# A change to a kernel

A Trainium2 kernel in raw Bass. Each change is traced through the code before it is run; then its result is given, and at the end why.

## The inputs

From the reference program:

~~~python
D_MODEL = 1024
BATCH = 1
SEQ = 256
DEPTH = 2
GRID_W = 64
CTX_LEN = 256
HEAD_DIM = 64
N_BRANCH = 4
BRANCH_W = 256
A_WIDTH = 256
NA_HEADS = 4
NA_WIN_R = 8
NA_WIN_C = 16
GQA_Q_HEADS = 4
GQA_KV_HEADS = 2
GQA_GROUP = GQA_Q_HEADS // GQA_KV_HEADS
Q_BLOCK = 128
ROPE_THETA = 10000.0
RWKV_HEADS = 4
RW = RWKV_HEADS * HEAD_DIM
LORA_W = 64
LORA_A = 64
LORA_G = 128
RW_SHIFT = 3 * RW + LORA_W + LORA_A
D_FF = 2816
NORM_EPS = 1e-6
LN_X_EPS = 64e-5
COLS_A = 3 * A_WIDTH
COLS_NA = 3 * NA_HEADS * HEAD_DIM
COLS_GQA = (GQA_Q_HEADS + 2 * GQA_KV_HEADS) * HEAD_DIM
COLS_RW = RW_SHIFT + LORA_G
D_IN = COLS_A + COLS_NA + COLS_GQA + COLS_RW
kernel_name = 'hybrid_parallel_dit_block'
_drawn_inputs = setup_inputs
def setup_inputs(seed: int = 0) -> dict:
    key = jax.random.key(seed)
    ks = iter(jax.random.split(key, 40))
    L = DEPTH
    D = D_MODEL
    def nrm(shape, scale):
        return jax.random.normal(next(ks), shape, jnp.float32) * scale
    def unif(shape, lo, hi):
        return jax.random.uniform(next(ks), shape, jnp.float32, lo, hi)
    return {
        'x': nrm((BATCH, SEQ, D), 1.0),
        'c': nrm((BATCH, D), 1.0),
        'ctx': nrm((BATCH, CTX_LEN, D), 1.0),
        'c_ctx': nrm((D,), 1.0),
        'ada_w': nrm((L, D, 6 * D), 0.5 * D ** -0.5),
        'ada_b': nrm((L, 6 * D), 0.02),
        'norm_mix_pre': 1.0 + nrm((L, D), 0.02),
        'norm_mix_post': 1.0 + nrm((L, D), 0.02),
        'norm_ffn_pre': 1.0 + nrm((L, D), 0.02),
        'norm_ffn_post': 1.0 + nrm((L, D), 0.02),
        'w_in': nrm((L, D, D_IN), D ** -0.5),
        'conv_a': nrm((L, 3, A_WIDTH), 3 ** -0.5),
        'na_bias': nrm((L, NA_HEADS, 2 * NA_WIN_R - 1, 2 * NA_WIN_C - 1), 0.1),
        'q_norm': 1.0 + nrm((L, HEAD_DIM), 0.02),
        'k_norm': 1.0 + nrm((L, HEAD_DIM), 0.02),
        'rw_mu': unif((L, 2, RW_SHIFT), 0.0, 1.0),
        'rw_w0': unif((L, 2, RW), -6.5, -1.5),
        'rw_w2': nrm((L, 2, LORA_W, RW), 0.1 * LORA_W ** -0.5),
        'rw_a0': nrm((L, 2, RW), 0.1),
        'rw_a2': nrm((L, 2, LORA_A, RW), 0.5 * LORA_A ** -0.5),
        'rw_kk': 0.85 + nrm((L, RW), 0.05),
        'rw_ka': 1.0 + nrm((L, RW), 0.05),
        'rw_rk': nrm((L, RWKV_HEADS, HEAD_DIM), 0.1),
        'rw_g2': nrm((L, LORA_G, RW), LORA_G ** -0.5),
        'rw_ln_w': 1.0 + nrm((L, RW), 0.02),
        'rw_ln_b': nrm((L, RW), 0.02),
        'w_branch': nrm((L, N_BRANCH, BRANCH_W, D), BRANCH_W ** -0.5),
        'w_gate': nrm((L, D, N_BRANCH * D), D ** -0.5),
        'b_gate': nrm((L, N_BRANCH * D), 0.02),
        'w_o': nrm((L, D, D), D ** -0.5),
        'ffn_up': nrm((L, D, 2 * D_FF), D ** -0.5),
        'ffn_conv': nrm((L, 3, 2 * D_FF), 3 ** -0.5),
        'ffn_down': nrm((L, D_FF, D), D_FF ** -0.5),
    }
def setup_inputs(seed=0):
    import zlib
    import numpy as np
    out = dict(_drawn_inputs(seed))
    spreads = {}
    factors = {'norm_mix_pre': 3.723,
     'norm_mix_post': 6.622,
     'norm_ffn_pre': 4.966,
     'norm_ffn_post': 6.781,
     'na_bias': 57.782,
     'q_norm': 33.364,
     'k_norm': 28.719,
     'rw_w2': 57.715,
     'rw_a0': 8.0,
     'rw_kk': 30.665,
     'rw_ka': 4.247,
     'rw_ln_w': 64.0,
     'rw_ln_b': 64.0,
     'b_gate': 8.0}
    for name, (base, spread) in spreads.items():
        noise = np.random.default_rng([zlib.crc32(name.encode()), seed]).standard_normal(out[name].shape)
        drawn = base * np.exp(spread * noise) if base else spread * noise
        out[name] = jnp.asarray(drawn.astype(out[name].dtype))
    for name, factor in factors.items():
        out[name] = (out[name] * factor).astype(out[name].dtype)
    return out
~~~

## The kernel

This version passes the check below. Parts that the changes do not touch are left out, as marked.

~~~python
from contextlib import ExitStack
import numpy as np
import concourse.bass as bass
from concourse import mybir
F32 = mybir.dt.float32
F32R = mybir.dt.float32r
ALU = mybir.AluOpType
ACT = mybir.ActivationFunctionType
AX = mybir.AxisListType.X
P = 128
LAYERS = 2
DM = 1024
KT = DM // P
CTX = 256
LAT = 256
T = CTX + LAT
# ... lines 17 to 21 left out
HD = 64
HEADS = 4
CH = 64
NCH = T // CH
NB = T // P
# ... lines 27 to 43 left out
SHIFTS = [6, 2, 3, 4, 5, 0, 1]
# ... lines 45 to 77 left out
NBANK = 8
def constants():
# ... lines 80 to 98 left out
    tok = np.arange(LAT)
    n_freq = HD // 4
    inv = (np.float32(10000.0) ** (-np.arange(n_freq, dtype=np.float32) / np.float32(n_freq))).astype(np.float32)
    row, col = (tok // GRID_W).astype(np.float32), (tok % GRID_W).astype(np.float32)
# ... lines 103 to 113 left out
    tiles = range(4) if l == 0 else range(2, 4)
    return [(g, h, q) for g in "BC" for pair in HEAD_PAIRS[g] for q in tiles for h in pair]
def gates_in_step(l, step):
    n = len(GATE_TILES) * 2 // len(attention_units(l))
    return GATE_TILES[n * step:n * step + n]
def modulation_jobs(blocks):
    jobs = []
    for n, b in enumerate(blocks):
        jobs.append(("mod",) + b)
# ... lines 123 to 128 stand in the diff
MOD_FIRST = [(0, n) for n in range(8)]
MOD_FIRST_ORDER = [n for q in range(4) for n in (q, 4 + q)]
MOD_BEFORE = [(0, n) for n in range(8, 24)] + [(1, n) for n in range(8)]
MOD_AFTER = [(1, n) for n in range(8, 24)]
def fill_plan():
    def chunks(l):
        return [("chunk", l, d, c) for d in range(2) for c in CHUNK_FILL[l]]
# ... lines 136 to 139 left out
    before = [("att", 0, i) for i in (4, 10, 16, 22, 28)] + chunks(0) \
        + [("gap", 0, 1)] * 2 + [("gap", 0, 2)] * 2 + [("end", 0, 0)] * 3
    after = [("gap", 1, 0), ("att", 1, 4)] + chunks(1) + [("gap", 1, 1)] * 2 + [("gap", 1, 2)] * 2
    for blocks, points in ((MOD_BEFORE, before), (MOD_AFTER, after)):
        jobs = modulation_jobs(blocks)
# ... lines 145 to 149 left out
FILL = fill_plan()
# ... lines 151 to 162 left out
def job_list():
    jobs = []
    for l in range(LAYERS):
# ... lines 166 to 172 left out
        for i in range(0, n + 2, 2):
# ... lines 174 to 183 left out
            if i >= 2:
                jobs += [("PV", l, i - 2), ("PV", l, i - 1)]
        for d in range(2):
            jobs += [(k, l, d, p) for p in range(2) for k in ("LM1", "ln")]
            jobs += [("bon", l, d, p) for p in range(2)]
            jobs += [("tok", l, d, "v", p) for p in range(2)]
            for n, z in enumerate(LEVELS):
# ... lines 191 to 205 stand in the diff
                    jobs += [("gate", l, j, i) for j in (2 * J, 2 * J + 1)]
                if (J, i) == MEAN_AT:
                    jobs += [("mean", l, p) for p in range(2)]
                jobs += [("br", l, j, i) for j in (2 * J, 2 * J + 1)]
                jobs += [(READOUT[J, i], l, p) for p in range(2) if (J, i) in READOUT]
        jobs += [("wo", l, j) for j in range(8)]
        jobs += [("ss", l, 1)] + FILL.get(("gap", l, 1), [])
        jobs += [("ss", l, 2)] + FILL.get(("gap", l, 2), [])
        for j in range(FT):
            jobs += [("up", l, j, 0), ("up", l, j, 1)]
        jobs += [("down", l, j) for j in range(8)]
        jobs += [("ss", l, 3)] + FILL.get(("end", l, 0), [])
# ... lines 218 to 227 stand in the diff
        place[name] = k
        needs[name] = {owner[k]} - {None}
        count[k] += 1
        release[name] = owner[k] = (k, count[k])
# ... lines 232 to 241 stand in the diff
        owner[k:k + n] = [release[name]] * n
        g += n
    return place, release, needs
# ... lines 245 to 248 left out
        if (l, job[2]) in MOD_FIRST or job[1:] in MOD_GAP:
# ... lines 250 to 264 left out
    for job in JOB:
# ... lines 266 to 283 left out
def build(nc, a, out):
    ctx = ExitStack()
    with ctx:
        def sb(name, shape):
            return ctx.enter_context(nc.sbuf_tensor(name, shape, F32))
        def sem(name):
            return ctx.enter_context(nc.semaphore(name))
# ... lines 291 to 293 left out
        ring = sb("ring", [P, RING, KT, SLOT_N])
        cvec = sb("cvec", [P, KT, 2])
        mod = sb("mod", [P, LAYERS, 48, 2])
        amod = sb("amod", [P, 4, 8, 2])
        omu = sb("omu", [P, 14])
        oka = sb("oka", [P, 2])
# ... lines 300 to 307 stand in the diff
        mrow = sb("mrow", [P, 2, SLOT_N])
        ps = ctx.enter_context(nc.psum_tensor("ps", [P, NBANK, 512], F32))
# ... lines 310 to 313 left out
        ctx.enter_context(nc.sbuf_tensor("arena", [P, 172 * 256], F32))
        def at(name, kb, shape, dtype=F32):
            return nc.alloc_sbuf_tensor_at(name, [P] + shape, dtype, offset=base + 1024 * kb)
        X = at("X", 0, [KT, T])
        YB = at("YB", 16, [KT, T])
# ... lines 319 to 346 left out
        def K(name, n=P):
            return con[:, CON[name]:CON[name] + n]
# ... lines 349 to 352 left out
        def view(f, o, *dims):
# ... lines 354 to 357 left out
            if len(dims) == 3:
                return v.rearrange("p (a b c) -> p a b c", a=dims[0], b=dims[1])
# ... lines 360 to 366 stand in the diff
        sbuf2 = view(Ef, 1536, 4, T)
# ... lines 368 to 374 stand in the diff
        TT = at("TT", 80, [2, NB, 2, CH])
        TN = at("TN", 84, [2, NB, 2, CH])
        XS = at("XS", 88, [2, 2, NB, CH2])
# ... lines 378 to 384 stand in the diff
        ar = by_pass("ar", 118, 32, 2, NCH, 2, CH)
        zr = by_pass("zr", 164, 40, 2, T)
# ... lines 387 to 389 left out
        G = by_pass("G", 40, 140, 2, T)
        winv = by_pass("winv", 44, 144, 2, T)
        kk = by_pass("kk", 52, 148, 2, T)
# ... lines 393 to 398 left out
        tokm = {m: view(Xf, 1024 * i, NB, 256) for i, m in enumerate("abkv")}
        toka = view(Xf, 0, 2, NCH, HD)
        siglg = at("siglg", 130, [T])
        wprev, wdec, awinv, betaw, bonus_src = sg, G, aa, t1, ksc
        def side(x):
            return slice(HD * x, HD * x + HD)
# ... lines 405 to 423 left out
        mm_done = sem("mm_done")
        bank_free = [sem(f"bank_free{i}") for i in range(NBANK)]
# ... lines 426 to 435 left out
        p_sum = sem("p_sum")
        kap_done = sem("kap_done")
# ... lines 438 to 445 stand in the diff
        acc_lo = sem("acc_lo")
        u_hi = sem("u_hi")
# ... lines 448 to 473 left out
        awinv_done = sem("awinv_done")
        scaled_k = sem("scaled_k")
        unit_k = sem("unit_k")
        rho_done = sem("rho_done")
        decay_done = sem("decay_done")
        bonus_in = sem("bonus_in")
        state_zero = sem("state_zero")
# ... lines 481 to 490 left out
        dve_chain = sem("dve_chain")
        pool_chain = sem("pool_chain")
# ... lines 493 to 499 stand in the diff
            return v.rearrange("p b y (g two n) -> p b y g two n", two=2, n=z)[:, :, :, :, 0, :]
        def done_at(name):
            return JOB[name] + 1
        def filled(eng, name):
            eng.wait_ge(mm_done, done_at(name))
            return bank(name)
        def frees(name):
            return bank_free[RELEASE[name][0]]
        def emptied(eng, name):
            eng.wait_ge(frees(name), RELEASE[name][1])
# ... lines 510 to 527 left out
        def _(sp):
            def ada_first(n):
                o = MOD_FIRST_ORDER.index(n)
                if o >= FIRST_SLOTS:
                    sp.wait_ge(mm_done, done_at(("mod", 0, MOD_FIRST_ORDER[o - FIRST_SLOTS])))
# ... lines 533 to 590 left out
        def _(pool):
# ... lines 592 to 596 left out
            def load_small(l):
                nb = a["na_bias"]
                for h in range(HEADS):
                    for half in range(2):
# ... lines 601 to 603 left out
                        pool.dma_start(bm[half * HD:(half + 1) * HD, h, :, :], src).then_inc(small_in[l], 16)
            emptied(pool, ("modt", 0, 7))
            load_small(0)
            for l in range(LAYERS):
# ... lines 608 to 635 left out
                blk = lambda v: v.rearrange("p (c t) -> p c t", c=NCH)
# ... lines 637 to 641 left out
                def rate_over_decay(d):
                    for p in range(2):
                        pool.wait_ge(decay_done, 2 * (2 * l + d) + p + 1)
                        pool.tensor_tensor(awinv[d][:, p, :], aa[d][:, p, :], winv[d][:, p, :], ALU.mult)\
                            .then_inc(awinv_done, 1)
                def receptance(d):
                    it = 2 * l + d
                    pool.wait_ge(shift_done, 7 * it + 7)
                    if d == 1:
                        pool.wait_ge(beta_done, 2 * it)
                    for p in range(2):
# ... lines 653 to 666 stand in the diff
                    pool.wait_ge(wend_done, it + 1)
                    for p in range(2):
                        pool.wait_ge(kap_done, 2 * it + p + 1)
                        if d == 1:
                            pool.wait_ge(mm_done, done_at(("tok", l, 0, "k", p)))
                        pool.tensor_tensor(blk(kapw[:, p, :]), blk(zk[d][:, p, :]), ends(p), ALU.mult).then_inc(kapw_done, 1)
                    for p in range(2):
# ... lines 674 to 679 stand in the diff
                        v = vT[d][:, p, c0:T]
                        if d == 0:
                            bo = bon[:, p, c0:T]
                            pool.tensor_tensor(bo, bo, v, ALU.mult).then_inc(bonus_done, 1)
                        else:
# ... lines 685 to 688 left out
                            pool.tensor_tensor(bo, bo, rev, ALU.add).then_inc(bonus_done, 1)
# ... lines 690 to 702 left out
                pool.wait_ge(mm_done, done_at(("PV", l, len(units) - 1)))
                pool.dma_start(g2[:, :], a["g2"][l]).then_inc(g2_in, 16)
                bonus(0)
                before_decay(1)
# ... lines 707 to 713 stand in the diff
                pool.wait_ge(shift_done, 7 * (2 * l + 1) + 7)
                pool.wait_ge(mm_done, done_at(("tok", l, 1, "k", 1)))
# ... lines 716 to 721 left out
                pool.wait_ge(mm_done, done_at(("y23", l, 1, 1)))
                for x in range(2):
                    pool.wait_ge(gate_saved[x], 16 * 8 * (l + 1))
                for J in range(4):
                    if J >= 2:
                        pool.wait_ge(mm_done, done_at(("br", l, 2 * J - 3, 3)))
# ... lines 728 to 742 left out
                for j in range(FT):
                    pool.wait_ge(silu_done, l * FT + j + 1)
                    u = CU[:, j % 2, c0:c1]
                    pool.tensor_tensor(u, u, (rs, rt)[j % 2][:, c0:c1], ALU.mult).then_inc(u_ready, 1)
# ... lines 747 to 751 left out
        def _(act):
            links = [0]
            def link(ins):
                links[0] += 1
                ins.then_inc(act_chain, 1)
# ... lines 757 to 782 left out
            def fill(point):
                for job in FILL.get(point, []):
                    if job[0] == "mod":
                        s = filled(act, job)
                        n = MOD_NO[job[1:]]
                        if n >= 2:
                            act.wait_ge(mm_done, done_at(("modt",) + rows[n % 2]))
                        rows[n % 2] = job[1:]
                        act.activation(mrow[:, n % 2, :], s[:, 0:SLOT_N], ACT.Copy).then_inc(frees(job), 1)
            rows = [None, None]
            def norm_finish(l, k, src, dst):
# ... lines 794 to 798 left out
                for i in range(KT + 1):
                    if i < KT:
                        act.wait_ge(h_half, 8 * no + i + 1)
                        for s in ss:
                            v = src[:, i, 256 * s:256 * s + 256]
                            ins = act.activation(v, v, ACT.Identity, bias=mod[:, l, shift + i, s:s + 1],
                                                 scale=amod[:, k, i, s:s + 1])
# ... lines 806 to 819 left out
            def first_rows(i):
                act.wait_ge(first_gain, i // 2 + 1)
                act.wait_ge(h_half, i + 1)
                for x in range(2):
                    v = Z[:, i, 256 * x:256 * x + 256]
                    ins = act.activation(v, v, ACT.Identity, bias=mod[:, 0, i, x:x + 1], scale=amod[:, 0, i, x:x + 1])
# ... lines 826 to 838 left out
            for l in range(LAYERS):
# ... lines 840 to 896 left out
                def low_rank(d, p):
# ... lines 898 to 904 left out
                    act.activation(ksc[d][:, p, :], aa[d][:, p, :], ACT.Identity, bias=oka[:, p:p + 1],
                                   scale=hka[:, p:p + 1]).then_inc(kscale_done, 1)
# ... lines 907 to 914 left out
                def key_logs(d):
                    act.preload_act_table_set(ROOT_TABLE)
                    for p in range(2):
                        emptied(act, ("kss", l, d, p))
                        act.activation(t1[d][:, p, :], t1[d][:, p, :], ACT.Ln).then_inc(klog_done, 1)
# ... lines 920 to 986 left out
                for d in range(2):
                    it = 2 * l + d
                    def token_major(m, p):
                        s = filled(act, ("tok", l, d, m, p))
                        act.activation(tokm[m][:, :, 128 * p:128 * p + 128], s.rearrange("p (b n) -> p b n", b=NB),
                                       ACT.Copy).then_inc(frees(("tok", l, d, m, p)), 1)
# ... lines 993 to 1005 left out
                    for n, z in enumerate(LEVELS):
                        for p in range(2):
                            transposed(z, p)
                        for job in LEVEL_EXTRA(l, d, n):
# ... lines 1010 to 1012 left out
                            elif job[0] == "ta":
                                s = filled(act, job)
                                for y in range(2):
                                    ins = act.activation(toka[side(y), p, :, :].rearrange("p c n -> p (c n)"), s[side(y), y, :],
                                                         ACT.Copy)
                                ins.then_inc(frees(job), 1)
# ... lines 1019 to 1022 left out
                            elif job[0] == "al":
                                if p == 0:
                                    act.wait_ge(kap_done, 2 * it + 2)
                                    act.wait_ge(awinv_done, 2 * it + 2)
# ... lines 1027 to 1034 left out
                        if d == 0 and n == 4:
                            emptied(act, ("z", l, Z_G))
                            act.activation(siglg[:, c0:c1], Z[:, Z_G, c0:c1], ACT.Tanh, scale=0.5).then_inc(lg_tanh, 1)
                            act.wait_ge(rho_done, 2 * it + 2)
                            act.wait_ge(wend_done, it + 1)
                            for n in range(4, 7):
                                shift_copy(1, n)
                    for p in range(2):
# ... lines 1043 to 1059 stand in the diff
                            decay(1, c - 2)
                    for p in range(2 if d == 0 else 0):
                        s = filled(act, ("y1", l, d, p))
                        for y in range(2):
                            ins = act.activation(YB[side(y), 6 + p, c0:T], s[side(y), y, c0:T], ACT.Copy)
                        ins.then_inc(frees(("y1", l, d, p)), 1)
# ... lines 1066 to 1083 left out
                for J in range(4):
# ... lines 1085 to 1104 left out
                    for j in (2 * J, 2 * J + 1):
                        act.wait_ge(gated, added(l, j, GATE_ORDER[3]))
                        act.activation(AR[:, 0, j, c0:c1], ACC[:, j, c0:c1], ACT.Copy).then_inc(acc_hi, 1)
# ... lines 1108 to 1154 left out
        def _(dve):
# ... lines 1156 to 1171 left out
            def fill(point):
                for job in FILL.get(point, []):
                    if job[0] == "modt":
                        _, l, n = job
                        s = filled(dve, job)
                        b = vc(l, "ada_b", 2 * n, 2).unsqueeze(2).to_broadcast([P, 2, 2])
                        dve.tensor_tensor(mod[:, l, 2 * n:2 * n + 2, :], s[:, 0:4].rearrange("p (a s) -> p a s", a=2),
                                          b, ALU.add).then_inc(frees(job), 1)
            def gains(l, ks):
# ... lines 1181 to 1183 left out
                for k in ks:
                    m, g = ((8, "mix_pre"), (16, "mix_post"), (32, "ffn_pre"), (40, "ffn_post"))[k]
                    gb = vc(l, g, 0, 8).unsqueeze(2).to_broadcast([P, 8, 2])
                    if k % 2 == 0:
                        ins = dve.scalar_tensor_tensor(amod[:, k, :, :], mod[:, l, m:m + 8, :], 1.0, gb,
                                                       ALU.add, ALU.mult)
                    else:
                        ins = dve.tensor_tensor(amod[:, k, :, :], mod[:, l, m:m + 8, :], gb, ALU.mult)
# ... lines 1192 to 1247 left out
            for l in range(LAYERS):
# ... lines 1249 to 1347 left out
                def unit_keys(d, p):
                    it = 2 * l + d
                    dve.wait_ge(kroot_done, 2 * it + p + 1)
                    dve.scalar_tensor_tensor(kk[d][:, p, :], kk[d][:, p, :], KK_SCALE, t1[d][:, p, :],
                                             ALU.mult, ALU.mult).then_inc(unit_k, 1)
                def alpha(d, p):
                    it = 2 * l + d
                    dve.wait_ge(unit_k, 2 * it + p + 1)
                    dve.wait_ge(decay_done, 2 * it + p + 1)
                    dve.tensor_tensor(ar[d][:, p, :, 0, :], blk(kk[d][:, p, :]), blk(wprev[d][:, p, :]), ALU.mult)
                def beta(d, p):
                    it = 2 * l + d
                    dve.wait_ge(awinv_done, 2 * it + p + 1)
                    dve.tensor_tensor(kk[d][:, p, :], kk[d][:, p, :], awinv[d][:, p, :], ALU.mult).then_inc(beta_done, 1)
# ... lines 1362 to 1431 left out
                for d in range(2):
                    it = 2 * l + d
                    def masked(name, LM, p):
# ... lines 1435 to 1439 left out
                        b0 = 2 * l
# ... lines 1441 to 1449 left out
                    for p in range(2):
# ... lines 1451 to 1453 left out
                        dve.tensor_tensor(t, s, square_mask("m1"), ALU.mult).then_inc(frees(("ln", l, d, p)), 1)
                        emptied(dve, ("ln", l, d, p))
                        dve.tensor_tensor(t, square_mask("eye"), t, ALU.subtract).then_inc(t_done, 1)
                    for n, z in enumerate(LEVELS):
                        for p in range(2):
                            s = filled(dve, ("sx", l, d, z, p))[:, :, 0:NB * CH2].rearrange("p x (b n) -> p x b n", b=NB)
                            dve.tensor_tensor(XS[:, p, :, :, :], s, half_mask(f"m{z}"), ALU.mult)\
                               .then_inc(frees(("sx", l, d, z, p)), 1)
# ... lines 1462 to 1469 left out
                        for p in range(2):
# ... lines 1471 to 1476 left out
                            dve.tensor_tensor(t, t, s, ALU.subtract).then_inc(frees(("sy", l, d, z, p)), 1)
# ... lines 1478 to 1487 left out
                                bonus_terms(1, p)
                    for p in range(2):
# ... lines 1490 to 1521 stand in the diff
                    if d == 1:
                        split_until(half_no(("gate", l, 0, GATE_ORDER[0])) + SPLIT)
                    def out_time(v):
                        return v.rearrange("p (s t) -> p s t", t=256)[:, :, ::-1]
                    for p in range(2):
                        if d == 1:
                            s = filled(dve, ("y1", l, d, p))
                            emptied(dve, ("y23", l, 0, p))
                            for y in range(2):
                                v = YB[side(y), 6 + p, c0:T].rearrange("p (s t) -> p s t", t=256)
                                ins = dve.tensor_tensor(v, v, out_time(s[side(y), y, c0:T]), ALU.add)
                            ins.then_inc(frees(("y1", l, d, p)), 1)
                    for p in range(2):
# ... lines 1535 to 1539 left out
                        dve.tensor_tensor(v, v, s, ALU.add).then_inc(frees(("y23", l, d, p)), 1)
# ... lines 1541 to 1554 left out
                for J in range(4):
                    for i in GATE_ORDER:
                        if (J, i) == MEAN_AT:
                            centred()
                        for j in (2 * J, 2 * J + 1):
# ... lines 1560 to 1571 left out
                            if i != GATE_ORDER[0]:
                                dve.tensor_tensor(o, o, gt, ALU.add).then_inc(gated, 1)
# ... lines 1574 to 1626 left out
        def _(pe):
            def job(name, ahead=0):
                g = JOB[name]
                assert g == count[0] + ahead, (name, g, count[0])
                for k, n in sorted(NEEDS[name]):
                    pe.wait_ge(bank_free[k], n)
                return bank(name)
            count = [0]
            def done(ins):
                count[0] += 1
                ins.then_inc(mm_done, 1)
# ... lines 1638 to 1686 left out
            def fill(point, kind=None):
                for name in FILL.get(point, []):
                    if kind not in (None, name[0]):
                        continue
                    if name[0] == "mod":
                        if name[1:] in MOD_FIRST:
                            n = MOD_FIRST_ORDER.index(name[2])
                            pe.wait_ge(ada_in[n % FIRST_SLOTS], 16 * (n // FIRST_SLOTS + 1))
                            w = ada[:, n % FIRST_SLOTS, :, :]
                        elif name[1:] in MOD_GAP:
                            n = MOD_GAP.index(name[1:])
                            pe.wait_ge(gap_in[n % 2], 16 * (n // 2 + 1))
                            w = gapbuf[:, n % 2, :, :]
                        else:
                            w = weights(("ada",) + name[1:])
                        o = job(name)
                        for k in range(KT):
                            g = k % STRIPS
                            last = pe.matmul(o[STRIP * g:STRIP * g + STRIP, 0:SLOT_N], cpad[:, k, :], w[:, k, :],
                                             start=(k < STRIPS), stop=(k >= KT - STRIPS))
                    else:
                        pe.wait_ge(const_early, 16)
                        emptied(pe, ("mod",) + name[1:])
                        o = job(name)
                        row = mrow[:, MOD_NO[name[1:]] % 2, :]
                        for x in range(2):
                            last = pe.matmul(o[:, 2 * x:2 * x + 2], row[:, P * x:P * x + P], K("fold", 2),
                                             start=True, stop=True)
                    done(last)
# ... lines 1716 to 1746 left out
            for l in range(LAYERS):
# ... lines 1748 to 1840 left out
                for d in range(2):
# ... lines 1842 to 1847 left out
                    def corners():
                        return [(c // 2, c % 2, y) for c in range(NCH) for y in range(2)]
# ... lines 1850 to 1880 left out
                    for n, z in enumerate(LEVELS):
# ... lines 1882 to 1895 left out
                        for extra in LEVEL_EXTRA(l, d, n):
# ... lines 1897 to 1915 left out
                            elif extra[0] == "xv":
# ... lines 1917 to 1923 left out
                                done(last)
                        for p in range(2):
                            emptied(pe, ("sx", l, d, z, p))
                            emptied(pe, ("tt", l, d, z, p))
                            o = job(("sy", l, d, z, p))
                            for b, x, y in corners():
# ... lines 1930 to 1940 stand in the diff
                            last = pe.matmul(o[side(x), y, CH * b:CH * b + CH], TT[side(y), p, b, x, :],
# ... lines 1942 to 1998 stand in the diff
                            at_b = b if d == 0 else 2 * (b // 2) + 1 - b % 2
                            dst = slice(CH * at_b, CH * at_b + CH)
                            for y in range(2):
                                h = 2 * p + y
                                pe.matmul(o[side(y), x, dst], tokm["v"][side(x), b, HD * h:HD * h + HD],
                                          LM2[side(x), h, b, CH:2 * CH], start=True, stop=False)
# ... lines 2005 to 2064 left out
def kernel(x, c, ctx, c_ctx, ada_w, ada_b, norm_mix_pre, norm_mix_post, norm_ffn_pre, norm_ffn_post,
# ... lines 2066 to 2091 left out
    ins, aps = {}, {}
    for n in IN_NAMES:
        v = np.ascontiguousarray(np.asarray(arrays[n]))
        ins["in_" + n] = v
        aps[n] = nc.dram_tensor("in_" + n, v.shape, mybir.dt.from_np(v.dtype), kind="ExternalInput").ap()
# ... lines 2097 to 2100 left out
~~~

## The check

Each version is built for the chip and then run in the instruction-level simulator with its race detector on. The run must end, and the outputs must be finite and agree with the reference within bounds. A version can fail by a data race, a semaphore race, a deadlock, NaN or inf, wrong values, a read of memory that it has not written, or a refusal by the build. The simulator fills memory that was never written with NaN and refuses most reads of bytes that still belong to an earlier tile. The race detector takes semaphore waits and drains, with what follows from them, as order. Queue order serves between TensorE's matmuls and transposes, except in the row-tile case below; on another engine it does not order a compute instruction's write after an earlier compute instruction's read, whatever the distance. It also counts as data races, when nothing orders them, two engines on one PSUM bank and 32-partition quadrant, reads included; two matmuls from different row tiles of one tiling mode into one bank and quadrant; and two Pool instructions in which different Q7 cores both read or both write the same 16 partitions, the cores being counted from each operand's start partition. A wait on an engine's compute instruction covers its earlier compute instructions. Most reads of SBUF or PSUM bytes last written under another tensor's name are refused, padding included.

## Change 1, to the kernel above

~~~diff
--- before.py
+++ after.py
@@ -123,6 +123,7 @@
         if n:
             jobs.append(("modt",) + blocks[n - 1])
     return jobs + [("modt",) + blocks[-1]]
+AT_STEP = (1, 2)
 CHUNK_FILL = {0: range(1, 7), 1: range(1, 6)}
 PREP_STEP = {0: dict(shift=1, key=3, low0=5, low1=6, rest=8, decay=10, root=11, keys=10, pair0=12, pair1=13),
              1: dict(shift=0, key=1, low0=2, low1=3, rest=4, decay=5, root=6, keys=5, pair0=6, pair1=7)}
@@ -191,15 +192,15 @@
                 jobs += [(k, l, d, z, p) for k in ("sx", "tt") for p in range(2)]
                 jobs += LEVEL_EXTRA(l, d, n)
                 jobs += [("sy", l, d, z, p) for p in range(2)]
+            jobs += [("kv", l, d)]
             jobs += [("tt", l, d, 2 * LEVELS[-1], p) for p in range(2)]
-            jobs += [(k, l, d, p) for k in ("u0", "at") for p in range(2)]
-            for c in range(NCH):
-                extra = FILL.get(("chunk", l, d, c), [])
-                if c:
-                    jobs += [("cu", l, d, c)] + [j for j in extra if j[0] == "mod"]
-                if c < NCH - 1:
-                    jobs += [("ch", l, d, c)] + [j for j in extra if j[0] == "modt"]
-            jobs += [(k, l, d, p) for k in ("y1", "y23") for p in range(2)]
+            jobs += [(k, l, d, p) for p in range(2) for k in ("a2", "u0")]
+            jobs += [("mt", l, d, p) for p in range(2)] + [("nc", l, d)]
+            for c in range(1, NCH - 1):
+                jobs += [("st", l, d, c)] + FILL.get(("chunk", l, d, c), [])
+                if c in AT_STEP:
+                    jobs += [("at", l, d, AT_STEP.index(c))]
+            jobs += [(k, l, d, p) for k in ("cu", "y1", "y23") for p in range(2)]
         for J in range(4):
             for i in GATE_ORDER:
                 if i not in GATE_EARLY:
@@ -218,10 +219,13 @@
     return {name: g for g, name in enumerate(jobs)}
 JOB = job_list()
 MOD_NO = {job[1:]: n for n, job in enumerate(j for j in JOB if j[0] == "mod")}
-PAIRED = {"LM1", "LM2", "ln", "sx", "sy", "xv", "u0", "ta", "at", "cu", "y1", "y23"}
+PAIRED = {"LM1", "LM2", "ln", "sx", "sy", "xv", "u0", "ta", "at", "a2", "kv", "cu", "y1", "y23"}
+IN_KV = {"nc", "st"}
+KV_LAST = {("kv", l, d): ("st", l, d, NCH - 2) for l in range(LAYERS) for d in range(2)}
 def bank_plan():
     place, release, needs = {}, {}, {}
     owner, count, g = [None] * NBANK, [0] * NBANK, 0
+    kept, until = (), -1
     early = list(JOB)[:JOB["z", 0, Z_ORDER[0]]]
     for name in early:
         k = NBANK - 2 + JOB[name] % 2
@@ -232,10 +236,17 @@
     for name in JOB:
         if name in place:
             continue
+        if name[0] in IN_KV:
+            place[name], needs[name] = place[("kv",) + name[1:3]], set()
+            continue
         n = 2 if name[0] in PAIRED else 1
         g += g % n
+        while JOB[name] < until and g % NBANK in kept:
+            g += n
         k = g % NBANK
         place[name] = k
+        if name in KV_LAST:
+            kept, until = (k, k + 1), JOB[KV_LAST[name]]
         needs[name] = {owner[x] for x in range(k, k + n)} - {None}
         count[k] += 1
         release[name] = (k, count[k])
@@ -300,8 +311,8 @@
         hka = sb("hka", [P, 2])
         hwa = sb("hwa", [P, 8])
         eps = sb("eps", [P, 2])
-        rs = sb("rs", [P, T])
-        rt = sb("rt", [P, T])
+        rst = sb("rst", [P, 2, T])
+        rs, rt = rst[:, 0, :], rst[:, 1, :]
         wendt = sb("wendt", [P, 4 * NCH])
         stat = sb("stat", [P, 3, 4])
         cpad = sb("cpad", [P, KT, STRIP])
@@ -360,7 +371,7 @@
             if len(dims) == 4:
                 return v.rearrange("p (a b c d) -> p a b c d", a=dims[0], b=dims[1], c=dims[2])
             return v
-        held = rs[:, :].rearrange("p (b a n) -> p b a n", b=4, a=2)
+        tok_a = rst[:, :, :].rearrange("p x (b h) -> p (x b) h", b=2)
         wend = [wendt[:, 2 * NCH * d:2 * NCH * d + 2 * NCH].rearrange("p (a c) -> p a c", a=2) for d in range(2)]
         vB = view(Ef, 0, 4, 256)
         vC = view(Ef, 1024, 4, 128)
@@ -368,7 +379,8 @@
         qtmp = YB[:, 6, :]
         qsq = [YB[:, 6, :], YB[:, 7, :], YB[:, 5, :]]
         qroot = [rs, rt, YB[:, 4, :]]
-        nu = at("nu", 164, [NB, 2, P])
+        nu = at("nu", 84, [NB, 2, P])
+        step = at("step", 164, [2, NCH, HD])
         state = at("state", 112, [NCH, 2, HD])
         bon = bm[:, :, :, :].rearrange("p h r c -> p (h r c)")[:, 0:2 * T].rearrange("p (a t) -> p a t", a=2)
         g2 = bm[:, :, :, :].rearrange("p h r c -> p (h r c)")[:, 2 * T:2 * T + 256]
@@ -378,7 +390,6 @@
         XV = at("XV", 92, [2, 2, NB, CH])
         LM1 = at("LM1", 96, [HEADS, NB, 2 * CH])
         LM2 = at("LM2", 104, [HEADS, NB, 2 * CH])
-        U0 = at("U0", 84, [NB, 2, 2, HD])
         AT = at("AT", 88, [2, T])
         def by_pass(name, first, second, *shape):
             return [at(f"{name}{d}", kb, list(shape)) for d, kb in enumerate((first, second))]
@@ -438,8 +449,8 @@
         kapw_done = sem("kapw_done")
         betaw_done = sem("betaw_done")
         wend_done = sem("wend_done")
-        nu_done = sem("nu_done")
-        held_done = sem("held_done")
+        state_made = sem("state_made")
+        diag_done = sem("diag_done")
         beta_done = sem("beta_done")
         bonus_done = sem("bonus_done")
         acc_hi = sem("acc_hi")
@@ -493,7 +504,7 @@
         stored = sem("stored")
         def bank(name):
             k = PLACE[name]
-            return ps[:, k:k + 2, :] if name[0] in PAIRED else ps[:, k, :]
+            return ps[:, k:k + 2, :] if name[0] in PAIRED | IN_KV else ps[:, k, :]
         def even_blocks(v, z):
             if len(v.shape) == 2:
                 return v.rearrange("p (g two n) -> p g two n", two=2, n=z)[:, :, 0, :]
@@ -653,14 +664,6 @@
                         pool.wait_ge(decay_done, 2 * it + p + 1)
                         pool.tensor_tensor(ar[d][:, p, c0 // CH:, 1, :], blk(zr[d][:, p, :])[:, c0 // CH:],
                                            blk(wdec[d][:, p, :])[:, c0 // CH:], ALU.mult).then_inc(rho_done, 1)
-                def removal_keys(d):
-                    it = 2 * l + d
-                    for p in range(2):
-                        pool.wait_ge(unit_k, 2 * it + p + 1)
-                        pool.wait_ge(decay_done, 2 * it + p + 1)
-                        pool.tensor_tensor(ar[d][:, p, :, 0, :], blk(kk[d][:, p, :]), blk(wprev[d][:, p, :]), ALU.mult)
-                        pool.wait_ge(awinv_done, 2 * it + p + 1)
-                        pool.tensor_tensor(kk[d][:, p, :], kk[d][:, p, :], awinv[d][:, p, :], ALU.mult).then_inc(beta_done, 1)
                 def to_chunk_end(d):
                     it = 2 * l + d
                     ends = lambda p: wend[d][:, p, :].unsqueeze(2).to_broadcast([P, NCH, CH])
@@ -674,6 +677,11 @@
                         pool.wait_ge(beta_done, 2 * it + p + 1)
                         pool.tensor_tensor(blk(betaw[d][:, p, :]), blk(kk[d][:, p, :]), ends(p), ALU.mult)\
                             .then_inc(betaw_done, 1)
+                    if it:
+                        pool.wait_ge(mm_done, done_at(("st", l - 1 + d, 1 - d, NCH - 2)))
+                    for p in range(2):
+                        pool.tensor_tensor(step[:, p, :, :], K("eye", CH).unsqueeze(1).to_broadcast([P, NCH, CH]), ends(p),
+                                           ALU.mult).then_inc(diag_done, 1)
                 def bonus(d):
                     for p in range(2):
                         emptied(pool, ("bon", l, d, p))
@@ -707,7 +715,6 @@
                 pool.wait_ge(lg_tanh, l + 1)
                 pool.tensor_scalar(siglg[:, c0:c1], siglg[:, c0:c1], 1.0, 0.5, ALU.add, ALU.mult).then_inc(lg_done, 1)
                 rate_over_decay(1)
-                removal_keys(1)
                 receptance(1)
                 to_chunk_end(1)
                 bonus(1)
@@ -1043,17 +1050,18 @@
                         transposed(2 * LEVELS[-1], p)
                     for p in range(2):
                         s = filled(act, ("u0", l, d, p))[:, :, 0:256].rearrange("p y (b n) -> p y b n", b=NB)
-                        act.activation(U0[:, :, :, p, :].rearrange("p b y n -> p y b n"), s, ACT.Copy)\
+                        act.activation(nu[:, :, :, HD * p:HD * p + HD].rearrange("p b y n -> p y b n"), s, ACT.Copy, scale=-1.0)\
                            .then_inc(frees(("u0", l, d, p)), 1)
-                    for p in range(2):
-                        s = filled(act, ("at", l, d, p))
-                        for y in range(2):
-                            ins = act.activation(AT[side(y), p, :], s[side(y), y, :], ACT.Copy)
-                        ins.then_inc(frees(("at", l, d, p)), 1)
-                    for c in range(NCH):
+                    if d == 0:
+                        key_logs(1)
+                    for c in range(1, NCH - 1):
                         fill(("chunk", l, d, c))
-                        if d == 0 and c == 0:
-                            key_logs(1)
+                        if c in AT_STEP:
+                            p = AT_STEP.index(c)
+                            s = filled(act, ("at", l, d, p))
+                            for y in range(2):
+                                ins = act.activation(AT[side(y), p, :], s[side(y), y, :], ACT.Copy)
+                            ins.then_inc(frees(("at", l, d, p)), 1)
                         if d == 0 and c == 1:
                             key_roots(1)
                         if d == 0 and c in (2, 3):
@@ -1490,32 +1498,33 @@
                         emptied(dve, ("tok", l, d, "b", p))
                     dve.memset(state[:, 0, :, :], 0.0).then_inc(state_zero, 1)
                     for p in range(2):
+                        s = filled(dve, ("a2", l, d, p))[:, :, 0:256].rearrange("p y (b n) -> p b y n", b=NB)
+                        dve.tensor_copy(tok_a[:, :, P * p:P * p + P].rearrange("p b (y n) -> p b y n", y=2), s)\
+                           .then_inc(frees(("a2", l, d, p)), 1)
+                    for p in range(2):
+                        m = step[:, p, 1:NCH - 1, :]
+                        s = filled(dve, ("mt", l, d, p)).rearrange("p (c n) -> p c n", c=NCH)[:, 1:NCH - 1, :]
+                        dve.wait_ge(diag_done, 2 * it + p + 1)
+                        dve.tensor_tensor(m, m, s, ALU.subtract).then_inc(frees(("mt", l, d, p)), 1)
+                    for c in range(NCH - 1):
+                        s = filled(dve, ("st", l, d, c) if c else ("nc", l, d))[:, :, HD * c:HD * c + HD]
+                        last = c == NCH - 2
+                        dve.tensor_copy(state[:, c + 1, :, :], s).then_inc(frees(("kv", l, d)) if last else state_made, 1)
+                        if d == 0 and c in (2, 3):
+                            unit_keys(1, c - 2)
+                        if d == 0 and c in (4, 5):
+                            alpha(1, c - 4)
+                        if c:
+                            fill(("chunk", l, d, c))
+                    b0 = 2 * l
+                    for p in range(2):
                         emptied(dve, ("u0", l, d, p))
-                    for c in range(NCH):
-                        q, b = side(c % 2), c // 2
-                        drop = U0[q, b, :, :, :].rearrange("p y a n -> p y (a n)")
-                        if c == 0:
-                            dve.tensor_scalar(nu[q, b, :, :], drop, -1.0, None, ALU.mult).then_inc(nu_done, 1)
-                        else:
-                            s = filled(dve, ("cu", l, d, c))
-                            dve.scalar_tensor_tensor(nu[q, b, :, :], s[q, :, 0:P], -1.0, drop, ALU.mult, ALU.subtract)\
-                               .then_inc(frees(("cu", l, d, c)), 1)
-                        if c < NCH - 1:
-                            new = state[:, c + 1, :, :]
-                            if c:
-                                w = wend[d][:, :, c].unsqueeze(2).to_broadcast([P, 2, HD])
-                                emptied(dve, ("ch", l, d, c - 1))
-                                dve.tensor_tensor(held[:, c % 4, :, :], state[:, c, :, :], w, ALU.mult).then_inc(held_done, 1)
-                                if d == 0 and c in (2, 3):
-                                    unit_keys(1, c - 2)
-                            s = filled(dve, ("ch", l, d, c))[:, 0:P].rearrange("p (a n) -> p a n", a=2)
-                            if c == 0:
-                                dve.tensor_copy(new, s).then_inc(frees(("ch", l, d, c)), 1)
-                            else:
-                                dve.wait_ge(held_done, (NCH - 2) * it + c)
-                                dve.tensor_tensor(new, s, held[:, c % 4, :, :], ALU.add).then_inc(frees(("ch", l, d, c)), 1)
-                        fill(("chunk", l, d, c))
+                        v = nu[:, b0:, :, HD * p:HD * p + HD].rearrange("p b y n -> p y b n")
+                        s = filled(dve, ("cu", l, d, p))[:, :, 0:256].rearrange("p y (b n) -> p y b n", b=NB)[:, :, b0:, :]
+                        dve.tensor_tensor(v, v, s, ALU.subtract).then_inc(frees(("cu", l, d, p)), 1)
                     if d == 0:
+                        for p in range(2):
+                            beta(1, p)
                         for p in range(2):
                             kappa(1, p)
                         chunk_ends(1)
@@ -1930,11 +1939,31 @@
                                 last = pe.matmul(o[side(x), y, CH2 * b:CH2 * b + CH2], TT[side(y), p, b, x, :],
                                                  XS[side(y), p, x, b, :], start=True, stop=True)
                             done(last)
+                    pairs = [(p, y) for p in range(2) for y in range(2)]
+                    def heads_of(p, y):
+                        return slice(P * p + HD * y, P * p + HD * y + HD)
+                    for m in "kb":
+                        for p in range(2):
+                            emptied(pe, ("tok", l, d, m, p))
+                    o = job(("kv", l, d))
+                    for c in range(NCH - 1):
+                        b, x = c // 2, c % 2
+                        for p, y in pairs:
+                            hs = heads_of(p, y)
+                            last = pe.matmul(o[side(y), p, HD * c:HD * c + HD], tokm["k"][side(x), b, hs], tokm["v"][side(x), b, hs],
+                                             start=(c == 0), stop=False, skip_group_check=True)
+                    done(last)
                     for p in range(2):
                         emptied(pe, ("sy", l, d, LEVELS[-1], p))
                         transposed(2 * LEVELS[-1], p)
                     for p in range(2):
                         emptied(pe, ("tt", l, d, 2 * LEVELS[-1], p))
+                        emptied(pe, ("ta", l, d, p))
+                        o = job(("a2", l, d, p))
+                        for b, x, y in corners():
+                            last = pe.matmul(o[side(x), y, HD * b:HD * b + HD], TT[side(y), p, b, x, :],
+                                             toka[side(y), p, 2 * b + x, :], start=True, stop=True)
+                        done(last)
                         emptied(pe, ("xv", l, d, p))
                         o = job(("u0", l, d, p))
                         for b, x, y in corners():
@@ -1942,57 +1971,63 @@
                                              XV[side(y), p, x, b, :], start=True, stop=True)
                         done(last)
                     for p in range(2):
-                        emptied(pe, ("ta", l, d, p))
-                        o = job(("at", l, d, p))
+                        emptied(pe, ("a2", l, d, p))
+                        o = job(("mt", l, d, p))
+                        for c in range(1, NCH - 1):
+                            b, x = c // 2, c % 2
+                            for y in range(2):
+                                hs = heads_of(p, y)
+                                last = pe.matmul(o[side(y), HD * c:HD * c + HD], tok_a[side(x), b, hs], tokm["b"][side(x), b, hs],
+                                                 start=True, stop=True)
+                        done(last)
+                    for p in range(2):
+                        emptied(pe, ("u0", l, d, p))
+                    o = job(("nc", l, d))
+                    for c in range(NCH - 1):
+                        b, x = c // 2, c % 2
+                        for p, y in pairs:
+                            last = pe.matmul(o[side(y), p, HD * c:HD * c + HD], tokm["b"][side(x), b, heads_of(p, y)],
+                                             nu[side(x), b, y, HD * p:HD * p + HD], start=False, stop=(c == 0),
+                                             skip_group_check=True)
+                    done(last)
+                    for p in range(2):
+                        emptied(pe, ("mt", l, d, p))
+                    for c in range(1, NCH - 1):
+                        pe.wait_ge(state_made, (NCH - 2) * it + c)
+                        o = job(("st", l, d, c))
+                        for p, y in pairs:
+                            last = pe.matmul(o[side(y), p, HD * c:HD * c + HD], step[side(y), p, c, :], state[side(y), c, p, :],
+                                             start=False, stop=True, skip_group_check=True)
+                        done(last)
+                        fill(("chunk", l, d, c))
+                        if c in AT_STEP:
+                            p = AT_STEP.index(c)
+                            o = job(("at", l, d, p))
+                            for b, x, y in corners():
+                                cc = 2 * b + x
+                                last = pe.matmul(o[side(y), y, CH * cc:CH * cc + CH], toka[side(y), p, cc, :],
+                                                 TT[side(y), p, b, x, :], start=True, stop=True)
+                            done(last)
+                    emptied(pe, ("kv", l, d))
+                    pe.wait_ge(state_zero, it + 1)
+                    for p in range(2):
+                        emptied(pe, ("at", l, d, p))
+                        o = job(("cu", l, d, p))
                         for b, x, y in corners():
                             c = 2 * b + x
-                            last = pe.matmul(o[side(y), y, CH * c:CH * c + CH], toka[side(y), p, c, :],
-                                             TT[side(y), p, b, x, :], start=True, stop=True)
+                            if b >= 2 * l:
+                                last = pe.matmul(o[side(x), y, HD * b:HD * b + HD], AT[side(y), p, CH * c:CH * c + CH],
+                                                 state[side(y), c, p, :], start=True, stop=True)
                         done(last)
-                    for m in "kb":
-                        for p in range(2):
-                            emptied(pe, ("tok", l, d, m, p))
-                    pairs = [(p, y) for p in range(2) for y in range(2)]
-                    for c in range(NCH):
-                        b, x = c // 2, c % 2
-                        if c:
-                            if c == 1:
-                                for p in range(2):
-                                    emptied(pe, ("at", l, d, p))
-                            emptied(pe, ("ch", l, d, c - 1))
-                            o = job(("cu", l, d, c))
-                            for p, y in pairs:
-                                last = pe.matmul(o[side(x), y, HD * p:HD * p + HD], AT[side(y), p, CH * c:CH * c + CH],
-                                                 state[side(y), c, p, :], start=True, stop=True)
-                            done(last)
-                            fill(("chunk", l, d, c), "mod")
-                        if c < NCH - 1:
-                            o = job(("ch", l, d, c))
-                            for p, y in pairs:
-                                hs = slice(P * p + HD * y, P * p + HD * y + HD)
-                                pe.matmul(o[side(y), HD * p:HD * p + HD], tokm["k"][side(x), b, hs], tokm["v"][side(x), b, hs],
-                                          start=(p == 0), stop=False, skip_group_check=True)
-                            if c:
-                                emptied(pe, ("cu", l, d, c))
-                            else:
-                                pe.wait_ge(nu_done, it + 1)
-                            for p, y in pairs:
-                                hs = slice(P * p + HD * y, P * p + HD * y + HD)
-                                last = pe.matmul(o[side(y), HD * p:HD * p + HD], tokm["b"][side(x), b, hs],
-                                                 nu[side(x), b, y, HD * p:HD * p + HD], start=False, stop=(p == 1),
-                                                 skip_group_check=True)
-                            done(last)
-                            fill(("chunk", l, d, c), "modt")
                     read = [(c, y) for c in range(NCH // 2 * l, NCH) for y in range(2)]
-                    pe.wait_ge(state_zero, it + 1)
                     for p in range(2):
                         o = job(("y1", l, d, p))
                         for c, y in read:
                             last = pe.matmul(o[side(y), y, CH * c:CH * c + CH], state[side(y), c, p, :], ar[d][side(y), p, c, 1, :],
                                              start=True, stop=True)
                         done(last)
-                    emptied(pe, ("cu", l, d, NCH - 1))
-                    for p in range(2):
+                    for p in range(2):
+                        emptied(pe, ("cu", l, d, p))
                         o = job(("y23", l, d, p))
                         for c in range(NCH // 2 * l, NCH):
                             b, x = c // 2, c % 2
~~~

### Trace

1. The hunks, in order.
- `AT_STEP` is new. The job list gains `kv`, `a2`, `mt`, `nc` and `st`, loses `ch`, moves `at`, and makes `cu` one job per p.
- `PAIRED` gains `a2` and `kv`. `IN_KV` jobs share the banks of `kv`, and `bank_plan` keeps those two banks out of use until `KV_LAST`.
- `rs` and `rt` become halves of `rst`; `held` gives way to `tok_a` over `rst`.
- `nu` moves to 84 KB, `step` takes 164 KB, `U0` goes.
- Semaphores: `nu_done` and `held_done` go; `state_made` and `diag_done` come.
- `bank()` gives two banks to `IN_KV`.
- Pool loses `removal_keys` and gains the `step` diagonals.
- ACT writes `nu` as minus `u0` and copies `at` within the steps.
- DVE copies `a2`, forms `step` minus `mt`, copies the states, subtracts `cu`, and runs `alpha(1)` and `beta(1)`.
- PE issues `kv`, `a2`, `mt`, `nc`, `st`, `at` and `cu`.

2. Does the PE order match the job list? The list has kv; tt0, tt1; a2 0, u0 0, a2 1, u0 1; mt0, mt1; nc; then st 1, fill 1, at 0; st 2, fill 2, at 1; st 3 to st 6 with their fills; cu0, cu1, y1, y23. PE issues the same order, and `fill(("chunk", l, d, c))` follows each `st` before `at`. `CHUNK_FILL` is `range(1, 7)` or `range(1, 6)`, inside c = 1 to 6. The `assert g == count[0] + ahead` holds for this stretch.

3. Bank allocation. `kept = (k, k + 1)` holds while `JOB[name] < until`. A paired job has even g after `g += g % n`, so it steps over the pair by 2; a single job steps by 1 twice. `nc` and `st` have no release of their own. The only release is `frees(("kv", l, d))`, given by DVE at c = 6. The next owner of those banks needs `owner[k]`, which is that release. No bank is handed out early.

4. `state_made`. DVE copies c = 0 to 6; c = 0 to 5 increment `state_made`, six per pass, and c = 6 frees `kv`. PE waits `(NCH - 2) * it + c` = 6·it + c for c = 1 to 6. At it = 0, c = 1, value 1 means that state 1 is written. At c = 6 the value is 6. At it = 3, c = 6 it is 24, the last value. Counts agree. DVE c = 0 waits on `nc`, and `nc` needs no state, so this chain has no cycle.

5. Accumulation bits. `kv` uses `start=(c == 0)` for each of four (p, y), each with its own bank k + p and quadrants side(y). The Trainium skill's PSUM page says that `first_mm` clears the whole bank over the quadrants written. The clear for (p, y) at c = 0 covers columns 64 to 447 of exactly that bank half. For c = 1 to 6, `start=False` overwrites on clear bits. `nc` then adds on set bits, and `st` adds on columns 64c. In queue order the sums are right.

6. Row tiles in `kv`. Both operands are `tokm["k"][side(x), b, hs]` and `tokm["v"][side(x), b, hs]`, with x = c % 2, and the output is `o[side(y), p, HD * c:HD * c + HD]`. At c = 0, (p, y) = (0, 0): input partitions 0 to 63, row tile 0, output bank k, partitions 0 to 63, columns 0 to 63. At c = 1, (0, 0): input partitions 64 to 127, row tile 64, output bank k, partitions 0 to 63, columns 64 to 127. K is 64 and M is 64 in both, so the tiling mode is one. Is there a wait between them? Between them stand only the matmuls (0,1), (1,0), (1,1) of c = 0; the waits on `tok` stand before `job(("kv", l, d))`, and `done(last)` comes after c = 6. Nothing orders the two.

7. Do disjoint columns excuse it? The Trainium skill's PSUM page states that two TensorE writes from different row tiles of one tiling mode into one bank × quadrant raise the collision, and that software must keep them apart. The check counts the same pair, and it excludes queue order across row tiles. Disjoint columns do not help. The first `start=True` clear and the later write also touch the same bits.

8. Do the retained jobs share this form? `sy` writes `o[side(x), y, ...]` from rows side(y): bank y follows the row tile. `at` writes bank y from rows side(y). The `v` part of `y23` writes `o[side(y), x, dst]` from rows side(x): bank x follows the row tile. The removed `ch` had one c, hence one x, per job, and its two accumulations both used side(x). In `kv` the bank is p, so the row half is no longer separated by bank. The suspicion stands.

9. `mt` and `nc`. `mt` is one bank, `o[side(y), HD * c:...]`, with `tok_a[side(x), ...]`: c = 1 uses rows 64 to 127 and c = 2 rows 0 to 63, for the same quadrants, with no wait between. `nc` repeats the form of `kv`. Both have the same fault. `a2` and `cu` write bank y from rows side(y), which is clean. `st` uses rows side(y) to columns side(y), one row tile per quadrant, and its wait for `state_made` covers `nc`.

10. DVE reads against PE writes in the kept banks. DVE reads state c = 1 after `filled(("st", l, d, 1))`; PE's `st` 2 waits for `state_made` 2, after that read. `nc` is read by DVE at c = 0, then `st` 1 waits for 1. These accesses alternate cleanly.

11. `step` at 164 KB takes 2·8·64·4 = 4096 bytes, the bytes of `zr[0]`. Pool reads `zr[0]` in `receptance` and later writes `step` on the same engine, which queue order does not cover. The waits on `wend_done`, `kap_done` and `beta_done` may carry the order through DVE, but the producers of the first two and the lines of `kappa` are left out. This stays open as a possible second race.

12. Other new reads. `tok_a` merges x stride 512 with b stride 256, which is regular. `nu` is fully written by ACT with `scale=-1.0`, and PE waits on `u0` before `nc`. DVE's update of `nu` follows `filled(("cu", ...))`, after `nc`. `state[:, 0]` is zeroed, and PE waits for `state_zero` before `cu`. The layout of the `eye` constant is left out, so the diagonals for side 1 cannot be confirmed.

13. Weighing. The job order, bank plan and state counts close. The row-tile conflict in `kv` is met in the first pass, l = 0, d = 0, between c = 0 and c = 1, and is certain in the code since no wait stands between. `nc` and `mt` repeat it; the `zr[0]` reuse is only possible and is of the same kind. The forecast is a data race on the `kv` bank.

Verdict before the run: it fails with a data race (chance of passing: 8 in 100).

### Result

The version failed with a data race.

~~~text
PsumBankConflict: PSUM bank conflict (core 0): PE WRITE(ps) and the earlier PE WRITE(ps) both use PSUM bank 6, partitions 0-31, and nothing orders them: the earlier instruction is PE instruction #1897 and engine PE is only synchronized with PE instructions through #1896. PSUM collision: two Tensor Engine matmuls from different row tiles (stationary operands at SBUF partitions 0 and 64, tiling mode 64x64) write the same PSUM bank quadrant (partitions 0-63 and 0-63) without ordering. The PE array runs different row tiles of one tiling mode concurrently; on trn2 this is NRT error 1004 (PSUM_COLLISION) at 4 or more fp32 columns per matmul and silently wrong sums at 1-2 columns.
Prior Instruction I-9393 :  PE Matmult wait:S[bank_free7]>=30 out=[dt.float32@ps_set+3072:[[4096, 64], [1, 64]]] in=[dt.float32@X_49_set+3072:[[4096, 64], [1, 64]], dt.float32@X_49_set+2048:[[4096, 64], [1, 64]]] start_tensor_calc=True stop_tensor_calc=False tile_size=(64, 64) tile_position=(0, 0) 
Current Instruction I-9397 :  PE Matmult out=[dt.float32@ps_set+3136:[[4096, 64], [1, 64]]] in=[dt.float32@X_49_set+265216:[[4096, 64], [1, 64]], dt.float32@X_49_set+264192:[[4096, 64], [1, 64]]] start_tensor_calc=False stop_tensor_calc=False tile_size=(64, 64) tile_position=(64, 0) 
~~~

## Trying a fix

Steps 6 and 7 found it: I-9393 is the `kv` matmul of c = 0 on row tile 0, I-9397 that of c = 1 on row tile 64, both in bank 6. Step 9 adds `mt` and `nc`; step 11's `zr[0]` reuse gets a wait on `rho_done`.

~~~diff
--- before.py
+++ after.py
@@ -500,4 +500,5 @@
         u_ready = sem("u_ready")
         act_chain = sem("act_chain")
+        row_done = sem("row_done")
         dve_chain = sem("dve_chain")
         pool_chain = sem("pool_chain")
@@ -678,4 +679,5 @@
                         pool.tensor_tensor(blk(betaw[d][:, p, :]), blk(kk[d][:, p, :]), ends(p), ALU.mult)\
                             .then_inc(betaw_done, 1)
+                    pool.wait_ge(rho_done, 2 * it + 2)
                     if it:
                         pool.wait_ge(mm_done, done_at(("st", l - 1 + d, 1 - d, NCH - 2)))
@@ -1642,4 +1644,9 @@
                 return bank(name)
             count = [0]
+            turns = [0]
+            def row_turn(ins):
+                turns[0] += 1
+                ins.then_inc(row_done, 1)
+                pe.wait_ge(row_done, turns[0])
             def done(ins):
                 count[0] += 1
@@ -1947,10 +1954,14 @@
                             emptied(pe, ("tok", l, d, m, p))
                     o = job(("kv", l, d))
-                    for c in range(NCH - 1):
-                        b, x = c // 2, c % 2
-                        for p, y in pairs:
-                            hs = heads_of(p, y)
-                            last = pe.matmul(o[side(y), p, HD * c:HD * c + HD], tokm["k"][side(x), b, hs], tokm["v"][side(x), b, hs],
-                                             start=(c == 0), stop=False, skip_group_check=True)
+                    for x in range(2):
+                        for c in range(x, NCH - 1, 2):
+                            b = c // 2
+                            for p, y in pairs:
+                                hs = heads_of(p, y)
+                                last = pe.matmul(o[side(y), p, HD * c:HD * c + HD], tokm["k"][side(x), b, hs],
+                                                 tokm["v"][side(x), b, hs],
+                                                 start=(c == 0), stop=False, skip_group_check=True)
+                        if x == 0:
+                            row_turn(last)
                     done(last)
                     for p in range(2):
@@ -1974,20 +1985,26 @@
                         emptied(pe, ("a2", l, d, p))
                         o = job(("mt", l, d, p))
-                        for c in range(1, NCH - 1):
-                            b, x = c // 2, c % 2
-                            for y in range(2):
-                                hs = heads_of(p, y)
-                                last = pe.matmul(o[side(y), HD * c:HD * c + HD], tok_a[side(x), b, hs], tokm["b"][side(x), b, hs],
-                                                 start=True, stop=True)
+                        for x in range(2):
+                            for c in range(2 - x, NCH - 1, 2):
+                                b = c // 2
+                                for y in range(2):
+                                    hs = heads_of(p, y)
+                                    last = pe.matmul(o[side(y), HD * c:HD * c + HD], tok_a[side(x), b, hs],
+                                                     tokm["b"][side(x), b, hs], start=True, stop=True)
+                            if x == 0:
+                                row_turn(last)
                         done(last)
                     for p in range(2):
                         emptied(pe, ("u0", l, d, p))
                     o = job(("nc", l, d))
-                    for c in range(NCH - 1):
-                        b, x = c // 2, c % 2
-                        for p, y in pairs:
-                            last = pe.matmul(o[side(y), p, HD * c:HD * c + HD], tokm["b"][side(x), b, heads_of(p, y)],
-                                             nu[side(x), b, y, HD * p:HD * p + HD], start=False, stop=(c == 0),
-                                             skip_group_check=True)
+                    for x in range(2):
+                        for c in range(x, NCH - 1, 2):
+                            b = c // 2
+                            for p, y in pairs:
+                                last = pe.matmul(o[side(y), p, HD * c:HD * c + HD], tokm["b"][side(x), b, heads_of(p, y)],
+                                                 nu[side(x), b, y, HD * p:HD * p + HD], start=False, stop=(c == 0),
+                                                 skip_group_check=True)
+                        if x == 0:
+                            row_turn(last)
                     done(last)
                     for p in range(2):
~~~

Each job now finishes its x = 0 matmuls before PE passes `row_done` to x = 1; c = 0 still comes first, so the clears stay right. The waits on `u0` and `state_made` separate `kv`, `nc` and `st`. One semaphore and four steps a pass are added, 16 in all. The `rho_done` wait follows `receptance` in Pool order for d = 1, and likely for d = 0. Left-out readers of `zr[0]`, `rst` or `ar[1]` may still race. Chance of passing: 62 in 100.

The patched version passed the check.

The run confirms that ordering the two row tiles in `kv`, `mt` and `nc` cures the fault; the patched version was not run on a chip. It gives up the overlap of x = 0 and x = 1 matmuls within each of those jobs. Choosing the bank by x, as the `v` part of `y23` does, is another place to mend. No run tested the `rho_done` wait alone, and its need rests on left-out lines. The patched run ended, so the wait does not deadlock for d = 0 or d = 1.

## Why change 1 failed

The deciding rule is in the message, the check's text and the Trainium skill's PSUM page: different row tiles of one tiling mode must not write one bank and quadrant unordered. Before the change, each `ch` job had one c, so both of its accumulations read from one `side(x)`. A chip would be harmed: 64 fp32 columns per matmul lie in the range where the skill reports error 1004.

The trace in hindsight. The forecast of the trace was right. Step 6 decided it, down to the two matmuls, and step 7 supplied the rule.

Recounted, 6·it + c reaches 24, and `step` takes 4096 bytes.

The fault in `mt` and `nc` (step 9) was not run alone; the patched version orders the row tiles there too. The doubt of step 11 rested on left-out lines and stays unsettled: the patched version adds a wait on `rho_done` before the `step` writes, and no run shows whether it was needed. The diagonals that step 12 could not confirm pass unchanged in the patched version, so the values that they give agree with the reference within the bounds.

To carry over. When matmuls for several chunks are merged into one job, list for each its operand start partition beside its output bank and quadrant. If the row tile changes within one tiling mode while the bank and a quadrant stay the same, the writes need a wait or a drain between them; disjoint columns do not make them safe.
